# A change to a kernel

A Trainium2 kernel in raw Bass. Each change is traced through the code before it is run; then its result is given, and at the end why.

## The inputs

From the reference program:

~~~python
D_MODEL = 1024
BATCH = 1
SEQ = 1024
DEPTH = 2
DEC_BATCH = 8
DEC_SEQ = 16
PAST_LEN = 512
CHUNK = 64
N_A_LAYERS = DEPTH // 2
N_B_LAYERS = DEPTH - N_A_LAYERS
A_HEADS = 8
A_DQK = D_MODEL // 16
A_DV = D_MODEL // A_HEADS
A_QK_WIDTH = A_HEADS * A_DQK
A_V_WIDTH = A_HEADS * A_DV
A_IN_WIDTH = 2 * A_QK_WIDTH + 2 * A_V_WIDTH + 2 * A_HEADS
GATE_CAP = 15.0
B_HEADS = 16
B_HD = D_MODEL // B_HEADS
Q_BLOCK = 128
KVF_WIDTH = 2 * D_MODEL + B_HEADS
D_FF = ((8 * D_MODEL // 3 + 255) // 256) * 256
EPS = 1e-6
kernel_name = "yoco_mlstm_fox_stream_step"
_drawn_inputs = setup_inputs
def setup_inputs(seed: int = 0) -> dict:
    key = jax.random.key(seed)
    ks = jax.random.split(key, 24)
    f32 = jnp.float32
    def nrm(k, shape, scale=1.0):
        return scale * jax.random.normal(k, shape, f32)
    def w(k, shape, fan_in):
        return jax.random.normal(k, shape, f32) * fan_in ** -0.5
    def gain(k, shape):
        return 1.0 + 0.05 * jax.random.normal(k, shape, f32)
    return dict(
        x_prompt=nrm(ks[0], (BATCH, SEQ, D_MODEL)),
        x_sample=nrm(ks[1], (DEC_BATCH, DEC_SEQ, D_MODEL)),
        cache_k=nrm(ks[2], (DEC_BATCH, PAST_LEN, B_HEADS, B_HD)),
        cache_v=nrm(ks[3], (DEC_BATCH, PAST_LEN, B_HEADS, B_HD)),
        cache_logf=jax.nn.log_sigmoid(jax.random.uniform(ks[4], (DEC_BATCH, PAST_LEN, B_HEADS), f32, 1.0, 4.0)),
        state_c=nrm(ks[5], (DEC_BATCH, N_A_LAYERS, A_HEADS, A_DV, A_DQK), 0.3),
        state_n=nrm(ks[6], (DEC_BATCH, N_A_LAYERS, A_HEADS, A_DQK), 0.3),
        state_m=jax.random.uniform(ks[7], (DEC_BATCH, N_A_LAYERS, A_HEADS), f32, -1.0, 1.0),
        g_mix=gain(ks[8], (DEPTH, D_MODEL)),
        g_ffn=gain(ks[9], (DEPTH, D_MODEL)),
        w_in_a=w(ks[10], (N_A_LAYERS, D_MODEL, A_IN_WIDTH), D_MODEL),
        b_i_a=nrm(ks[11], (N_A_LAYERS, A_HEADS), 0.1),
        b_f_a=jax.random.uniform(ks[12], (N_A_LAYERS, A_HEADS), f32, 3.0, 6.0),
        g_head_a=gain(ks[13], (N_A_LAYERS, A_V_WIDTH)),
        w_out_a=w(ks[14], (N_A_LAYERS, A_V_WIDTH, D_MODEL), A_V_WIDTH),
        g_kv=gain(ks[15], (D_MODEL,)),
        w_kvf=w(ks[16], (D_MODEL, KVF_WIDTH), D_MODEL),
        b_f_b=jax.random.uniform(ks[17], (B_HEADS,), f32, 1.0, 4.0),
        g_k=gain(ks[18], (B_HD,)),
        w_qg_b=w(ks[19], (N_B_LAYERS, D_MODEL, 2 * D_MODEL), D_MODEL),
        g_q_b=gain(ks[20], (N_B_LAYERS, B_HD)),
        w_o_b=w(ks[21], (N_B_LAYERS, D_MODEL, D_MODEL), D_MODEL),
        w_gu=w(ks[22], (DEPTH, D_MODEL, 2 * D_FF), D_MODEL),
        w_down=w(ks[23], (DEPTH, D_FF, D_MODEL), D_FF),
    )
def setup_inputs(seed=0):
    import zlib
    import numpy as np
    out = dict(_drawn_inputs(seed))
    spreads = {}
    factors = {'cache_logf': 4.176, 'g_q_b': 8.0}
    for name, (base, spread) in spreads.items():
        noise = np.random.default_rng([zlib.crc32(name.encode()), seed]).standard_normal(out[name].shape)
        drawn = base * np.exp(spread * noise) if base else spread * noise
        out[name] = __import__('jax').numpy.asarray(drawn.astype(out[name].dtype))
    for name, factor in factors.items():
        out[name] = (out[name] * factor).astype(out[name].dtype)
    return out
~~~

## The kernel

This version passes the check below. Parts that the changes do not touch are left out, as marked.

~~~python
import concourse.bass as bass
from concourse import mybir
from contextlib import ExitStack, contextmanager
fp32 = mybir.dt.float32
fp32r = mybir.dt.float32r
ACT = mybir.ActivationFunctionType
ALU = mybir.AluOpType
AX = mybir.AxisListType
P = 128
D = 1024
SEQ = 1024
DEC_BATCH, DEC_SEQ, PAST = 8, 16, 512
# ... lines 13 to 782 left out
def mlstm(nc, g, qkvo, h_d, running, c_out, n_out, state_c=None, state_n=None):
# ... lines 784 to 787 left out
    with Scope(nc, tag) as s:
# ... lines 789 to 832 left out
        def exists(i):
            return not isinstance(i, int) or 0 <= i < N_C
# ... lines 835 to 838 left out
        with nc.Block() as block:
# ... lines 840 to 894 left out
            def _(pe):
# ... lines 896 to 981 left out
                def chunk(i, slot):
                    for j in range(A_PAIRS):
                        if j and exists(i + 1):
                            turn(i + 1, 1 - slot, j - 1)
                        ni, nslot, nj = ahead(i, slot, j, 2)
                        if exists(ni):
                            bias(ni, nslot, nj)
                        ni, nslot, nj = ahead(i, slot, j, 1)
                        if exists(ni):
# ... lines 991 to 1021 left out
            def _(act):
# ... lines 1023 to 1045 left out
                def chunk(i, slot):
                    for j in range(A_PAIRS):
                        u = i * A_PAIRS + j
                        if j and exists(i + 1):
                            copy_turned(i + 1, 1 - slot, j - 1)
                        ni, _, nj = ahead(i, slot, j, 2)
                        if exists(ni):
# ... lines 1053 to 1061 left out
                        if j == A_PAIRS - 1 and exists(i - 1):
# ... lines 1063 to 1079 left out
            def _(dve):
# ... lines 1081 to 1115 left out
                def chunk(i, slot):
                    for j in range(A_PAIRS):
                        u = i * A_PAIRS + j
                        if j == 1:
                            if exists(i - 1):
                                finish(i - 1, 1 - slot)
                            if exists(i + 1):
                                token_factors(i + 1, 1 - slot)
                        ni, nslot, nj = ahead(i, slot, j, 2)
                        if exists(ni):
                            argument(ni, nslot, nj)
                        ni, nslot, nj = ahead(i, slot, j, 1)
                        if exists(ni):
# ... lines 1129 to 1170 left out
        loaded, filled, made, own_made, abs_done, exp_done, sum_done, ln_done, lf_done, out_turned, out_copied, turned, copied, cum_done, stored, chain_sem, wide_made = (
            s.sem(n) for n in ("loaded", "filled", "made", "own_made", "abs", "exp", "sum", "ln", "lf_done", "out_turned", "out_copied",
                               "turned", "copied", "cum_done", "stored", "chain", "wide"))
        banks = [s.ps(f"turn{i}", [P, CB]) for i in range(2)]
        outp = s.ps("outp", [P, NT, B_H])
        with nc.Block() as block:
            @block.sync
            def _(sp):
                sp.dma_start(lf[:, :], gates_d).then_inc(loaded, 16)
                sp.dma_start(bias[:, :], b_f.rearrange("(h o) -> h o", o=1)).then_inc(loaded, 16)
                for k in range(DEC_BATCH):
                    sp.dma_start(cached[:, k], cache_logf[k].rearrange("(t p) h -> p t h", p=P)).then_inc(loaded, 16)
                sp.wait_ge(cum_done, 1)
                sp.dma_start(ncp_d, ncp[:, :]).then_inc(stored, 16)
                sp.wait_ge(out_copied, 1)
                sp.dma_start(logf_prompt[0].rearrange("(t p) h -> p t h", p=P), out[:, 0:NP, :]).then_inc(g.late_stored, 16)
                sp.dma_start(logf_sample.rearrange("s t h -> (s t) h"), out[:, NP, :]).then_inc(g.late_stored, 16)
                for k in range(DEC_BATCH):
                    sp.wait_ge(cum_done, 2 + k)
                    sp.dma_start(ncd_d[k], ncd[:, k:k + 1, :].to_broadcast((B_H, DEC_SEQ, DK))).then_inc(g.late_stored, 16)
                sp.wait_ge(stored, 16)
            @block.gpsimd
            def _(pool):
                pool.memset(ones[:, :], 1.0).then_inc(filled, 1)
                pool.memset(g.own[:, :], 1.0).then_inc(filled, 1)
                pool.memset(wide[:, :, :], 0.0).then_inc(filled, 1)
                pool.wait_ge(filled, 3)
                pool.affine_select(out=g.own[:, :], in_=g.own[:, :], compare_op=ALU.is_ge, fill=0.0,
                                   base=0, pattern=[[-DEC_SEQ, DEC_BATCH]], channel_multiplier=1).then_inc(own_made, 1)
                pool.wait_ge(own_made, 1)
                pool.affine_select(out=g.own[:, :], in_=g.own[:, :], compare_op=ALU.is_ge, fill=0.0,
                                   base=DEC_SEQ - 1, pattern=[[DEC_SEQ, DEC_BATCH]], channel_multiplier=-1).then_inc(own_made, 1)
                pool.affine_select(out=wide[:, :, :], in_=wide[:, :, :], compare_op=ALU.is_ge, fill=NEG,
                                   base=0, pattern=[[-DEC_SEQ, DEC_BATCH], [-1, DEC_SEQ]], channel_multiplier=1).then_inc(made, 1)
            @block.scalar
            def _(act):
                log_sigmoid_act(act, u[:, :], (w[:, :], lw[:, :]), (abs_done, 1), exp_done, (sum_done, 1), ln_done)
                for k in range(DEC_BATCH):
                    act.wait_ge(turned, k + 1)
                    act.activation(lall[:, k, 0:PAST], banks[k % 2][0:B_H, :], ACT.Copy).then_inc(copied, 1)
            @block.vector
            def _(dve):
                c = Chain(dve, chain_sem)
                dve.wait_ge(loaded, 16 * (2 + DEC_BATCH))
                c.link(dve.tensor_scalar(lf[:, :], lf[:, :], bias[:, :], None, ALU.add))
                log_sigmoid_dve(dve, c, lf[:, :], u[:, :], w[:, :], lw[:, :], abs_done, exp_done, sum_done, ln_done)
                dve.sem_inc(lf_done, 1)
                dve.wait_ge(filled, 3)
                dve.tensor_tensor_scan(ncp[:, :], ones[:, 0:SEQ], lf[:, 0:SEQ], 0.0, ALU.mult, ALU.subtract).then_inc(cum_done, 1)
                c.link(dve.tensor_copy(lall[:, :, PAST:DK], lf[:, SEQ:T_ALL].rearrange("h (s t) -> h s t", t=DEC_SEQ)))
                for k in range(DEC_BATCH):
                    dve.wait_ge(copied, k + 1)
                    dve.tensor_tensor_scan(ncd[:, k, :], ones[:, 0:DK], lall[:, k, :], 0.0, ALU.mult, ALU.subtract).then_inc(cum_done, 1)
                dve.wait_ge(out_turned, 1)
                dve.tensor_copy(out[:, :, :], outp[:, :, :]).then_inc(out_copied, 1)
                dve.wait_ge(own_made, 2)
                dve.wait_ge(made, 1)
                c.link(dve.tensor_reduce(g.parity[:, :], g.own[:, :].rearrange("p (c e) -> p e c", e=2), axis=AX.X, op=ALU.add))
                c.link(dve.tensor_tensor(wide[:, :, :], wide[:, :, :], spread(g.own[:, :], DEC_SEQ), ALU.mult))
                c.link(dve.tensor_reduce(g.mask_new[:, :], wide[:, :, :].rearrange("p c k -> p k c"), axis=AX.X, op=ALU.add))
            @block.tensor
            def _(pe):
                pe.wait_ge(loaded, 16 * (2 + DEC_BATCH))
                for k in range(DEC_BATCH):
                    if k >= 2:
                        pe.wait_ge(copied, k - 1)
                    for t in range(PAST_T):
                        ins = pe.transpose(banks[k % 2][0:B_H, t * P:(t + 1) * P], cached[:, k, t, :], g.ident[:, :])
                    ins.then_inc(turned, 1)
                pe.wait_ge(lf_done, 1)
                for t in range(NT):
                    ins = pe.transpose(outp[:, t, :], lf[:, t * P:(t + 1) * P], g.ident[0:B_H, 0:B_H])
                ins.then_inc(out_turned, 1)
def fox_prompt(nc, g, q_d, k_prompt, v_prompt, ncp_d, o_d, cache_k):
    UNITS = 2 * NP
    CPP = P
    SLOTS = 2
    AHEAD, PROBS = 2, 4
    kv = k_prompt.rearrange("(t p) d -> p t d", p=P)
    vv = v_prompt.rearrange("(t p) d -> p t d", p=P)
# ... lines 1251 to 1257 stand in the diff
        for u in range(UNITS):
            if with_incoming and FIRST_IN <= u < FIRST_IN + len(IN):
                at, freed_at[0] = at + 1, freed_at[0] + 1
                incoming[u] = (IN[u - FIRST_IN], at, freed_at[0])
                bank = 0
            groups[u] = []
            for a in range(0, u // 2 + 1, 4):
                bank = 1 - bank
                at, freed_at[bank] = at + 1, freed_at[bank] + 1
                groups[u].append((bank, range(a, min(a + 4, u // 2 + 1)), at, freed_at[bank]))
        return groups, incoming, at, freed_at
    every, incoming, PER_PAIR, FREED = layout(True)
    final = layout(False)[0]
    last_in, last_in_freed = incoming[FIRST_IN + len(IN) - 1][1:]
    def groups(j, u):
        return (final if not exists(j + 1) else every)[u]
    def exists(j):
        return not isinstance(j, int) or 0 <= j < B_PAIRS
    def turned_count(j, n):
        return len(IN) + j * PER_PAIR + n
    def freed_count(j, bank, n):
        return (len(IN) if bank == 0 else 0) + j * FREED[bank] + n
    with Scope(nc, "fprompt") as s:
        kq = s.sb("kq", [P, 2, NP, CPP])
        twice = s.sb("twice", [P, 2, NP * 2, 2, B_HD])
        v, ncum = s.sb("v", [P, SLOTS, NP, CPP]), s.sb("ncum", [P, SLOTS, 2, SEQ])
        kk, kl = s.sb("kk", [P, SLOTS, 2, SEQ], fp32r), s.sb("kl", [P, SLOTS, 2, SEQ], fp32r)
        qq = s.sb("qq", [P, SLOTS, 2, SEQ], fp32r)
        ident_r, mask_r = s.sb("ident_r", [P, P], fp32r), s.sb("mask_r", [P, P], fp32r)
        prob, pt = s.sb("prob", [P, PROBS, SEQ]), s.sb("pt", [P, 2, NP, P])
        mx, rs, rinv = s.sb("mx", [P, PROBS]), s.sb("rs", [P, PROBS]), s.sb("rinv", [P, 2])
        o = s.sb("o", [P, SLOTS, NP, CPP])
        (k_loaded, q_loaded, turned, in_high, scores_ready, shifted, max_done, exp_done, pv_ready, o_done, chain_sem, made) = (
            s.sem(n) for n in ("k_loaded", "q_loaded", "turned", "in_high", "scores_ready", "shifted", "max_done",
                               "exp_done", "pv_ready", "o_done", "chain", "made"))
        doubled = s.sem("doubled")
        freed = [s.sem("freed_by_dve"), s.sem("freed_by_act")]
        nc_loaded, v_loaded, stored = ([s.sem(f"{n}{i}") for i in range(SLOTS)] for n in ("nc_loaded", "v_loaded", "stored"))
        settled = s.sem("settled")
        ps = [s.ps(f"scores{e}", [P, SEQ]) for e in range(2)]
        tb = [s.ps(f"turn{i}", [P, 4, P]) for i in range(2)]
        po = [s.ps(f"o_psum{e}", [P, B_HD]) for e in range(2)]
        def pairs(engine, body, chain=None):
            run(engine, B_PAIRS // SLOTS, lambda i: [body(SLOTS * i + slot, slot) for slot in range(SLOTS)],
                chain, peel_last=True, per=SLOTS * UNITS)
        def ahead(j, slot, u):
            return (j, slot, u + AHEAD) if u + AHEAD < UNITS else (j + 1, 1 - slot, u + AHEAD - UNITS)
        def before(j, slot, u):
            return (j, slot, u - 1) if u else (j - 1, 1 - slot, UNITS - 1)
        def copy_probs(engine, copy, bank, j, u):
            for b, tiles, n, _ in groups(j, u):
                if b != bank:
                    continue
                engine.wait_ge(turned, turned_count(j, n))
                if u >= 2 or not below(j, 1):
                    engine.wait_ge(pv_ready, j * UNITS + u - 1)
                copy(pt[:, u % 2, tiles[0]:tiles[-1] + 1, :], tb[bank][:, 0:len(tiles), :]).then_inc(freed[bank], 1)
        with nc.Block() as block:
            @block.sync
            def _(sp):
                def load_kq(j):
                    cols = bass.ds(j * CPP, CPP)
                    sp.dma_start(kq[:, 0], kv[:, :, cols]).then_inc(k_loaded, 16)
                    sp.dma_start(kq[:, 1], qv[:, :, cols]).then_inc(q_loaded, 16)
                def load(j, slot):
                    cols = bass.ds(j * CPP, CPP)
                    if exists(j + 1):
                        wait(sp, doubled, 4 * j + 4)
                        load_kq(j + 1)
                    if not below(j, SLOTS):
                        wait(sp, shifted, (j - 1) * UNITS)
                    for e in range(2):
                        sp.dma_start(ncum[:, slot, e, :], ncp_d[bass.ds(2 * j + e, 1), :].to_broadcast((P, SEQ))).then_inc(nc_loaded[slot], 16)
                    if not below(j, SLOTS):
                        wait(sp, pv_ready, (j - 1) * UNITS)
                    sp.dma_start(v[:, slot], vv[:, :, cols]).then_inc(v_loaded[slot], 16)
                load_kq(0)
                pairs(sp, load)
                for slot in range(SLOTS):
                    sp.wait_ge(v_loaded[slot], 16 * (B_PAIRS // SLOTS))
            @block.gpsimd
            def _(pool):
                def double(j):
                    if not below(j, 1):
                        wait(pool, turned, len(IN) if below(j, 2) else turned_count(j - 2, last_in))
                    for part in range(2):
                        wait(pool, (k_loaded, q_loaded)[part], j * 16 + 16)
                        src = kq[:, part].rearrange("p t (e d) -> p (t e) d", d=B_HD)
                        for r in range(2):
                            pool.tensor_tensor(twice[:, part, :, r, :], src, g.one[:, :].rearrange("p (a b) -> p a b", a=1).to_broadcast(src.shape),
                                               ALU.mult).then_inc(doubled, 1)
                def store(j, slot):
                    if exists(j + 1):
                        double(j + 1)
                    wait(pool, o_done, j * UNITS + UNITS)
                    pool.dma_start(ov[:, :, bass.ds(j * CPP, CPP)], o[:, slot]).then_inc(stored[slot], 16)
                double(0)
                pairs(pool, store)
                for slot in range(SLOTS):
                    pool.wait_ge(stored[slot], 16 * (B_PAIRS // SLOTS))
            @block.tensor
            def _(pe):
                def turn_in(j, slot, item, bank_count):
                    part, e, h = item
                    pe.wait_ge(doubled, 4 * j + 2 * part + 2)
                    if bank_count is not None:
                        pe.wait_ge(freed[0], bank_count)
                    for m in range(4):
                        both = twice[:, part, 2 * (4 * h + m) + e].rearrange("p r d -> p (r d)")
                        ins = pe.transpose(tb[0][:, m, :], both, g.ident[:, :])
                    ins.then_inc(turned, 1)
                def scores(j, slot, u):
                    i, e = u // 2, u % 2
                    if u >= 2 or not below(j, 1):
                        pe.wait_ge(shifted, j * UNITS + u - 1)
                    if u == 0:
                        pe.wait_ge(freed[0], len(IN) if below(j, 1) else freed_count(j - 1, 0, last_in_freed))
                    qs, width = slice(i * P, (i + 1) * P), (i + 1) * P
                    for a in range(0, width, CB):
                        b = min(a + CB, width)
                        pe.matmul(ps[e][:, a:b], qq[:, slot, e, qs], kk[:, slot, e, a:b], start=True, stop=False)
                        pe.matmul(ps[e][:, a:b], qq[0:B_HD, slot, e, qs], kl[0:B_HD, slot, e, a:b], start=False, stop=(b < width))
                    pe.matmul(ps[e][:, width - P:width], ident_r[:, :], mask_r[:, :], start=False, stop=True).then_inc(scores_ready, 1)
                def turn(j, u):
                    pe.wait_ge(exp_done, j * UNITS + u + 1)
                    for bank, tiles, n, freed_n in groups(j, u):
                        if freed_n > 1 or bank == 0 or not below(j, 1):
                            pe.wait_ge(freed[bank], freed_count(j, bank, freed_n - 1))
                        for m, t in enumerate(tiles):
                            ins = pe.transpose(tb[bank][:, m, :], prob[:, u % PROBS, t * P:(t + 1) * P], g.ident[:, :])
                        ins.then_inc(turned, 1)
                def weigh(j, slot, u):
                    i, e = u // 2, u % 2
                    for bank, tiles, n, freed_n in groups(j, u):
                        pe.wait_ge(freed[bank], freed_count(j, bank, freed_n))
                    if u >= 2 or not below(j, 1):
                        pe.wait_ge(o_done, j * UNITS + u - 1)
                    if u == 0:
                        pe.wait_ge(v_loaded[slot], (j - slot) * 8 + 16)
                    for t in range(i + 1):
                        ins = pe.matmul(po[e][:, :], pt[:, u % 2, t, :], v[:, slot, t, e * B_HD:(e + 1) * B_HD], start=(t == 0), stop=(t == i))
# ... lines 1399 to 1410 stand in the diff
                            weigh(bj, bslot, bu)
                pe.wait_ge(made, 2)
                for n, item in enumerate(IN):
                    turn_in(0, 0, item, n if n else None)
                for u in range(AHEAD):
                    scores(0, 0, u)
                pairs(pe, pair)
                weigh(B_PAIRS - 1, SLOTS - 1, UNITS - 1)
            @block.vector
            def _(dve):
                c = Chain(dve, chain_sem)
                def low_in(j, slot, item, n):
                    part, e, h = item
                    cols = slice(h * CB, (h + 1) * CB)
                    dve.wait_ge(in_high, n)
                    rows, high, low = ((slice(0, B_HD), kk, kl), (slice(B_HD, P), qq, qq))[part]
                    dve.tensor_tensor(low[rows, slot, e, cols], tb[0][rows, :, :].rearrange("p t n -> p (t n)"),
                                      f32(high[rows, slot, e, cols]), ALU.subtract).then_inc(freed[0], 1)
                def shift(j, slot, u):
                    e, width, k = u % 2, (u // 2 + 1) * P, u % PROBS
                    dve.wait_ge(scores_ready, j * UNITS + u + 1)
                    if u == 0:
                        dve.wait_ge(nc_loaded[slot], (j - slot) * 16 + 32)
                    if u >= PROBS or not below(j, 1):
                        fu, fj = (u - PROBS, j) if u >= PROBS else (u - PROBS + UNITS, j - 1)
                        dve.wait_ge(turned, turned_count(fj, groups(fj, fu)[-1][2]))
                    settle(dve, settled)
                    dve.tensor_tensor_reduce(out=prob[:, k, 0:width], in0=ps[e][:, 0:width], in1=ncum[:, slot, e, 0:width], scale=1.0, scalar=-3e38,
                                             op0=ALU.add, op1=ALU.max, accum_out=mx[:, k:k + 1]).then_inc(shifted, 1)
                    dve.wait_ge(shifted, j * UNITS + u + 1)
                    dve.tensor_scalar(mx[:, k:k + 1], mx[:, k:k + 1], -1.0, None, ALU.mult).then_inc(max_done, 1)
                def invert_sum(u):
                    c.mark(dve.reciprocal(rinv[:, u % 2:u % 2 + 1], rs[:, u % PROBS:u % PROBS + 1]))
                def scale_out(j, slot, u):
                    i, e = u // 2, u % 2
                    c.join()
                    dve.wait_ge(pv_ready, j * UNITS + u + 1)
                    if u == 0 and not below(j, SLOTS):
                        dve.wait_ge(stored[slot], (j - slot) * 8)
# ... lines 1450 to 1460 stand in the diff
                        copy_probs(dve, dve.tensor_copy, 0, j, u)
                        if exists(bj):
                            scale_out(bj, bslot, bu)
                dve.tensor_copy(ident_r[:, :], g.ident[:, :]).then_inc(made, 1)
                dve.tensor_copy(mask_r[:, :], g.mask_qk[:, :]).then_inc(made, 1)
                for n, item in enumerate(IN):
                    low_in(0, 0, item, n + 1)
                for u in range(AHEAD):
                    shift(0, 0, u)
                pairs(dve, pair, c)
                invert_sum(UNITS - 1)
                scale_out(B_PAIRS - 1, SLOTS - 1, UNITS - 1)
            @block.scalar
            def _(act):
                def high_in(j, slot, item, count):
                    part, e, h = item
                    act.wait_ge(turned, count)
                    act.activation((kk, qq)[part][:, slot, e, h * CB:(h + 1) * CB], tb[0][:, :, :].rearrange("p t n -> p (t n)"),
                                   ACT.Copy).then_inc(in_high, 1)
                def exponential(j, u):
                    k, width = u % PROBS, (u // 2 + 1) * P
                    act.wait_ge(max_done, j * UNITS + u + 1)
                    if u >= PROBS or not below(j, 1):
                        act.wait_ge(o_done, j * UNITS + u - PROBS + 1)
                    act.activation(prob[:, k, 0:width], prob[:, k, 0:width], ACT.Exp, bias=mx[:, k:k + 1],
                                   accum_out=rs[:, k:k + 1]).then_inc(exp_done, 1)
                def copy(out, in_):
                    return act.activation(out, in_, ACT.Copy)
                def pair(j, slot):
                    for u in range(UNITS):
                        if u in incoming and exists(j + 1):
                            item, n, _ = incoming[u]
                            high_in(j + 1, 1 - slot, item, turned_count(j, n))
                        copy_probs(act, copy, 1, j, u)
                        nj, _, nu = ahead(j, slot, u)
                        if exists(nj):
                            exponential(nj, nu)
                        if below(j, 1) and u == UNITS // 2:
                            act.dma_start(g.run_k[:, :, :], cache_k[0].rearrange("(t p) h d -> p t (h d)", p=P)).then_inc(g.run_k_loaded, 16)
                for n, item in enumerate(IN):
                    high_in(0, 0, item, n + 1)
                for u in range(AHEAD):
                    exponential(0, u)
                pairs(act, pair)
def fox_running(nc, g, q_d, cache_k, cache_v, k_sample, v_sample, ncd_d, half_d, o_d):
    HALVES = 2
    JH = B_PAIRS // HALVES
    NS = DEC_SEQ
    SLOTS = 2
    kc = cache_k.rearrange("s (t p) h d -> s p t (h d)", p=P)
    vc = cache_v.rearrange("s (t p) h d -> s p t (h d)", p=P)
    kn_d, vn_d = k_sample.rearrange("s t h d -> s t (h d)"), v_sample.rearrange("s t h d -> s t (h d)")
    qn_d = q_d[NT - 1].rearrange("(s t) d -> s t d", t=NS)
    with Scope(nc, "frun") as s:
        k, small = g.run_k, s.sb("small", [NS, 2, D])
        v, vn, ncum = s.sb("v", [P, SLOTS, PAST_T, D]), s.sb("vn", [NS, SLOTS, D]), s.sb("ncum", [P, SLOTS, HALVES, DK])
        kt, ktn, qb = s.sb("kt", [P, SLOTS, B_PAIRS, PAST]), s.sb("ktn", [P, B_PAIRS, NS]), s.sb("qb", [P, B_PAIRS, 2 * NS])
        prob, pt, ptn = s.sb("prob", [P, HALVES, DK]), s.sb("pt", [P, HALVES, PAST_T, P]), s.sb("ptn", [NS, HALVES, P])
        mx, rs, rinv, sel = s.sb("mx", [P, 2]), s.sb("rs", [P, 2]), s.sb("rinv", [P, 2]), s.sb("sel", [P, 2, 2])
        o = s.sb("o", [P, HALVES, B_HD])
        names = ("k_loaded", "kn_loaded", "qn_loaded", "turned", "copied", "small_turned", "kn_copied", "qn_copied", "filled", "scores_ready",
                 "shifted", "max_done", "exp_done", "p_turned", "p_copied", "pv_ready", "o_done", "chain", "moved")
        (k_loaded, kn_loaded, qn_loaded, turned, copied, small_turned, kn_copied, qn_copied, filled, scores_ready,
         shifted, max_done, exp_done, p_turned, p_copied, pv_ready, o_done, chain_sem, moved) = (s.sem(n) for n in names)
        v_loaded, vn_loaded, nc_loaded = ([s.sem(f"{n}{i}") for i in range(SLOTS)] for n in ("v_loaded", "vn_loaded", "nc_loaded"))
        stored = [s.sem(f"stored{i}") for i in range(HALVES)]
        settled, pe_settled = s.sem("settled"), s.sem("pe_settled")
        ps = s.ps("scores", [P, 2 * CB])
        tb = [s.ps(f"turn{i}", [P, 4, P]) for i in range(2)]
        tp = [s.ps(f"pturn{i}", [P, 4, P]) for i in range(2)]
        small_p, po = s.ps("small_p", [P, CB]), s.ps("o_psum", [P, P])
        def streams(engine, body, chain=None):
            run(engine, DEC_BATCH // SLOTS, lambda i: [body(SLOTS * i + slot, slot) for slot in range(SLOTS)], chain, peel_last=True)
        def exists(i):
            return not isinstance(i, int) or i < DEC_BATCH
        with nc.Block() as block:
            @block.sync
            def _(sp):
                def load(i2):
                    for slot in range(SLOTS):
# ... lines 1541 to 1574 left out
            def _(pe):
# ... lines 1576 to 1634 left out
                def stream(i, slot):
                    more = exists(i + 1)
# ... lines 1637 to 1656 left out
            def _(act):
# ... lines 1658 to 1674 left out
                def stream(i, slot):
                    more = exists(i + 1)
# ... lines 1677 to 1689 left out
            def _(dve):
# ... lines 1691 to 1726 left out
                def stream(i, slot):
# ... lines 1728 to 1732 left out
                    if exists(i + 1):
# ... lines 1734 to 1832 left out
~~~

## The check

Each version is built for the chip and then run in the instruction-level simulator with its race detector on. The run must end, and the outputs must be finite and agree with the reference within bounds. A version can fail by a data race, a semaphore race, a deadlock, NaN or inf, wrong values, a read of memory that it has not written, or a refusal by the build. The simulator fills memory that was never written with NaN and refuses most reads of bytes that still belong to an earlier tile.

## Change 1, to the kernel above

~~~diff
--- before.py
+++ after.py
@@ -1251,7 +1251,7 @@
     qv = q_d[0:NP].rearrange("t p d -> p t d")
     ov = o_d[0:NP].rearrange("t p d -> p t d")
     IN = [(part, e, h) for part in range(2) for e in range(2) for h in range(NP // 4)]
-    FIRST_IN = 6
+    FIRST_IN = 0
     def layout(with_incoming):
         at, freed_at, incoming, groups = 0, [0, 0], {}, {}
         bank = 0
@@ -1399,12 +1399,12 @@
                     ins.then_inc(pv_ready, 1)
                 def pair(j, slot):
                     for u in range(UNITS):
+                        if u in incoming and exists(j + 1):
+                            item, n, freed_n = incoming[u]
+                            turn_in(j + 1, 1 - slot, item, freed_count(j, 0, freed_n - 1))
                         nj, nslot, nu = ahead(j, slot, u)
                         if exists(nj):
                             scores(nj, nslot, nu)
-                        if u in incoming and exists(j + 1):
-                            item, n, freed_n = incoming[u]
-                            turn_in(j + 1, 1 - slot, item, freed_count(j, 0, freed_n - 1))
                         turn(j, u)
                         bj, bslot, bu = before(j, slot, u)
                         if exists(bj):
@@ -1450,11 +1450,11 @@
                     dve.tensor_scalar(o[:, slot, i, e * B_HD:(e + 1) * B_HD], po[e][:, :], rinv[:, e:e + 1], None, ALU.mult).then_inc(o_done, 1)
                 def pair(j, slot):
                     for u in range(UNITS):
+                        if u in incoming and exists(j + 1):
+                            low_in(j + 1, 1 - slot, incoming[u][0], (j + 1) * len(IN) + u - FIRST_IN + 1)
                         nj, nslot, nu = ahead(j, slot, u)
                         if exists(nj):
                             shift(nj, nslot, nu)
-                        if u in incoming and exists(j + 1):
-                            low_in(j + 1, 1 - slot, incoming[u][0], (j + 1) * len(IN) + u - FIRST_IN + 1)
                         bj, bslot, bu = before(j, slot, u)
                         if exists(bj):
                             invert_sum(bu)
~~~

### Trace

1. The hunks, in order.
 - Hunk 1: `FIRST_IN` goes from 6 to 0. `layout` changes with it: `incoming`, the groups' tb banks, and the `turned` and `freed` indices.
 - Hunk 2, PE `pair`: `turn_in` (reads `twice`, writes `tb[0]`, waits on `doubled` and `freed[0]`) moves ahead of `scores`.
 - Hunk 3, DVE `pair`: `low_in` (reads `tb[0]`, writes `kl`/`qq`, waits on `in_high`) moves ahead of `shift`.

2. Layout by hand. UNITS = 16 and IN has 8 items, so `incoming` covers u = 0..7. Each of those units sets bank = 0, then its only group (u//2+1 ≤ 4 tiles) takes bank 1. Units 8..15 each have two groups, in banks 0 and 1. FREED = [16, 16] and PER_PAIR = 8 + 8 + 16 = 32. PE still issues `turn_in(u)` before `turn(u)`, and DVE still does `low_in(u)` before `copy_probs(..., 0, ...)`, so both orders match the counters. `final` has no incoming items and its counts start from the same per-pair base. The indices agree.

3. Is `kk`/`qq` of slot 1-slot overwritten while pair j-1 still reads it? The last reader is `scores(j-1, 15)`, issued at u = 13 of pair j-1. `high_in` waits on `turned` from a later PE transpose, and the Trainium skill's tensor engine page states that matmuls complete in program order. `low_in` follows through `in_high`. That suspicion is closed.

4. Does `scores(j+1, 0)` see the low parts? It issues at u = 14 of pair j and waits on `freed_count(j, 0, last_in_freed)`, with last_in_freed = 8. This is `low_in` of u = 7. Bank 0 frees 1..8 in the pair are exactly the eight `low_in`s. Covered.

5. Within a middle step, say u = 4: `turn_in` needs `low_in` of u = 3, `high_in` needs that `turn_in`, and `low_in` needs that `high_in`. `scores(6)` needs `shift` of unit 4, done at step 2. `turn(4)` needs exp of unit 4, also from step 2, and the ACT copy of unit 3. `weigh(3)` needs the copy of unit 3. Each dependency points to an earlier step or earlier in this one, so PE, ACT and DVE have no cycle among themselves here.

6. Who supplies `doubled` for the earlier `turn_in`? At pair j, u = 0, PE runs `pe.wait_ge(doubled, 4 * j + 2 * part + 2)` with j+1, hence 4(j+1)+2. Pool increments by 4 per `double`. Its order is double(0); store(0) = double(1), `wait(pool, o_done, j * UNITS + UNITS)`, DMA; store(1) = double(2), and so on.

7. Pair 0: `turn_in(1, item 0)` waits for doubled ≥ 6. double(1) waits for `turned` ≥ 8 from the prologue and for kq loads, which sync issues after doubled ≥ 4. Nothing in pair 0 is required, so it arrives; doubled reaches 8. Pair 0 runs through u = 15, where DVE does scale_out of unit 14. o_done is now 15.

8. Pair 1, u = 0: PE first meets `turn_in(2, ...)`, waiting for doubled ≥ 10. Pool must run double(2) for that, but stands in store(0) at o_done ≥ 16. The sixteenth increment is `scale_out(0, slot 0, 15)`, reached through `before(1, slot, 0)` at u = 0 of pair 1 on DVE.

9. Can DVE get there? Its first instruction in that step is now `low_in(2, ...)`, waiting for in_high ≥ 2*8+0-0+1 = 17. ACT has given 16; the next is `high_in(2, ...)`, which waits on the `turned` of the blocked PE transpose. Separately, `scale_out` of unit 15 needs pv_ready ≥ 16 from `weigh(0, 0, 15)`, which stands in PE's stream after the same blocked `turn_in`.

10. The cycle is: PE waits on `doubled` (Pool), Pool waits on o_done 16 (DVE), and DVE waits behind `in_high` (ACT, then PE), as well as on PE's `weigh`. Engine streams wait in program order, and no other line printed increments these semaphores. With FIRST_IN = 6, step u = 0 had no incoming item, so unit 15 finished and Pool had six units for double(2). Even with the old order inside a step, `weigh` comes after `turn_in`, so u = 0 itself is the fault.

11. Could double(2) be released otherwise? Its own wait, `turned_count(0, last_in)`, is satisfied in pair 0, but it sits behind the o_done wait on Pool. `exists(2)` is true for an integer or a loop variable, so the item is not skipped.

12. Weighing: data hazards in the moved code close through `turned`, `in_high` and `freed[0]`. The circular wait at the start of pair 1 does not depend on timing and is met on every schedule. The forecast is a hang of `fox_prompt`.

Verdict before the run: it deadlocks (chance of passing: 3 in 100).

### Result

The version deadlocked.

~~~text
DeadlockException: Deadlock detected!
simulate(): machine quiescent with 7 timeline(s) still parked — deadlock:
  Core 0: PL waits for DVE, DVE waits for ACT, ACT waits for PE, PE waits for PL.
  The program has branches, so an instruction said to be still to come may never run.
  Core 0: PL is stuck at I-11682 (DMACopy, kernel.py:1353): fprompt_o_done (Sem120) is 15 and must be >= 16. DVE I-14277 (TensorScalarPtr, kernel.py:1450) would add 1, but comes 7 instructions after I-14267, where DVE is stuck; 80 more instructions would add to it.
  Core 0: DVE is stuck at I-14267 (TensorTensor, kernel.py:1427): fprompt_in_high (Sem114) is 16 and must be >= 17. ACT I-15695 (Activation, kernel.py:1478) would add 1, but ACT is stuck at it; 31 more instructions would add to it.
  Core 0: ACT is stuck at I-15695 (Activation, kernel.py:1478): fprompt_turned (Sem113) is 40 and must be >= 41. PE I-12176 (Matmult, kernel.py:1367) would add 1, but comes 4 instructions after I-12172, where PE is stuck; 151 more instructions would add to it.
  Core 0: PE is stuck at I-12172 (EventSemaphore, just before kernel.py:1367): fprompt_doubled (Sem123) is 8 and must be >= 10. PL I-11685 (TensorTensor, kernel.py:1347) would add 1, but comes 2 instructions after I-11682, where PL is stuck; 15 more instructions would add to it.
  Core 0: SP is stuck at I-21301 (FusedRegOps, just before kernel.py:1320): fprompt_doubled (Sem123) is 8 and must be >= 12. PL I-11685 (TensorTensor, kernel.py:1347) would add 1, but comes 2 instructions after I-11682, where PL is stuck; 15 more instructions would add to it.
~~~

## Trying a fix

Steps 8 to 10 found it: Pool waits for `o_done` 16 (at 15), DVE for `in_high` 17, ACT for `turned` 41, PE for `doubled` 10. `FIRST_IN = 0` set it off; a repair must finish unit 15 before the first incoming item, so unit 1 is the earliest start.

~~~diff
--- before.py
+++ after.py
@@ -1252,5 +1252,5 @@
     ov = o_d[0:NP].rearrange("t p d -> p t d")
     IN = [(part, e, h) for part in range(2) for e in range(2) for h in range(NP // 4)]
-    FIRST_IN = 0
+    FIRST_IN = 1
     def layout(with_incoming):
         at, freed_at, incoming, groups = 0, [0, 0], {}, {}
~~~

Step u = 0 now runs `weigh` and `scale_out` of the previous unit 15, so Pool passes `o_done` 16 and can double before `turn_in` at u = 1. Incoming items cover u = 1..8. At u = 8 bank 0 takes the item, then the second group, leaving PER_PAIR 32, FREED [16, 16] and last_in_freed 8. The moved orders stay. The remaining risk is a count hidden in left-out helpers, which seems small. Chance of passing: 93 in 100.

The patched version passed the check.

The run confirms that a free u = 0 breaks the ring and that both moved orders pass with it; it did not test either order alone, and the patched version was not run on a chip. The patch cures the fault and gives up the incoming item at u = 0. "must finish unit 15" is too strong: in `store`, doubling two pairs ahead of the `o_done` wait appears to break the ring too.

## Why change 1 failed

Each engine takes its waits in program order, as the messages show, so an item that stands ahead of `weigh` or `scale_out` at u = 0 has to have its doubling released without the previous pair's unit 15. Before the change, u = 0 held no item and unit 15 finished there. A chip would hang too (not run): the waits cannot be met, which the Trainium skill's page on debugging hangs lists as a cause.

The trace in hindsight. The forecast was right, by the real cause. Steps 6 to 10 decided it and hold: Pool's order puts double(2) behind the wait for the previous pair's last unit, while PE needs it at the first step of pair 1. Steps 3 and 4, on overwriting `kk`/`qq` and on reading the low parts, were reasoned from printed waits. The deadlocked run stopped too early to test them fully; the patched version keeps those waits, with the items one unit later, and ran through all pairs without a race reported.

To carry over. When a prefetch step is moved earlier in a software pipeline, check whether its producer queue first waits for work that the waiting engines reach only after the prefetch step, as here for the previous pair's last unit.
